# A change to a kernel

A Trainium2 kernel in raw Bass. Each change is traced through the code before it is run; then its result is given, and at the end why.

## The inputs

From the reference program:

~~~python
D_MODEL = 2048
BATCH = 1
SEQ = 512
DEPTH = 1
D_INNER = D_MODEL
GLA_WIDTH = D_INNER // 2
GLA_HEADS = 4
GLA_HEAD_V = GLA_WIDTH // GLA_HEADS
GLA_HEAD_K = GLA_HEAD_V // 2
GLA_KEY_WIDTH = GLA_HEADS * GLA_HEAD_K
GLA_LOWRANK = 16
GLA_TAU = 16.0
HGRN_WIDTH = D_INNER - GLA_WIDTH
HGRN_EXPAND = 128
HGRN_HEADS = HGRN_WIDTH // HGRN_EXPAND
HGRN_HEAD_V = HGRN_WIDTH // HGRN_HEADS
CHUNK = 64
EPS = 1e-6
SPLIT_SIZES = (GLA_KEY_WIDTH, GLA_KEY_WIDTH, GLA_WIDTH, GLA_WIDTH, GLA_LOWRANK,
               HGRN_WIDTH, HGRN_WIDTH, HGRN_WIDTH, HGRN_WIDTH)
D_PROJ = sum(SPLIT_SIZES)
kernel_name = "hymba_gla_hgrn2_parallel_layer"
_drawn_inputs = setup_inputs
def setup_inputs(seed: int = 0) -> dict:
    key = jax.random.key(seed)
    ks = jax.random.split(key, 12)
    f32 = jnp.float32
    x = jax.random.normal(ks[0], (BATCH, SEQ, D_MODEL), f32)
    norm_w = 1.0 + 0.02 * jax.random.normal(ks[1], (DEPTH, D_MODEL), f32)
    w_in = jax.random.normal(ks[2], (DEPTH, D_MODEL, D_PROJ), f32) * D_MODEL ** -0.5
    gla_w_up = jax.random.normal(ks[3], (DEPTH, GLA_LOWRANK, GLA_KEY_WIDTH), f32) * GLA_LOWRANK ** -0.5
    gla_b_up = 0.1 * jax.random.normal(ks[4], (DEPTH, GLA_KEY_WIDTH), f32)
    gla_norm_w = 1.0 + 0.02 * jax.random.normal(ks[5], (DEPTH, GLA_WIDTH), f32)
    hgrn_lb_logits = 0.5 * jax.random.normal(ks[6], (DEPTH + 1, HGRN_WIDTH), f32)
    hgrn_norm_w = 1.0 + 0.02 * jax.random.normal(ks[7], (DEPTH, HGRN_WIDTH), f32)
    w_out = jax.random.normal(ks[8], (DEPTH, D_INNER, D_MODEL), f32) * D_INNER ** -0.5
    final_norm_w = 1.0 + 0.02 * jax.random.normal(ks[9], (D_MODEL,), f32)
    return {"x": x, "norm_w": norm_w, "w_in": w_in, "gla_w_up": gla_w_up,
            "gla_b_up": gla_b_up, "gla_norm_w": gla_norm_w,
            "hgrn_lb_logits": hgrn_lb_logits, "hgrn_norm_w": hgrn_norm_w,
            "w_out": w_out, "final_norm_w": final_norm_w}
def setup_inputs(seed=0):
    import zlib
    import numpy as np
    out = dict(_drawn_inputs(seed))
    spreads = {}
    factors = {'gla_b_up': 3.589, 'gla_norm_w': 7.445, 'hgrn_norm_w': 7.912, 'final_norm_w': 2.786}
    for name, (base, spread) in spreads.items():
        noise = np.random.default_rng([zlib.crc32(name.encode()), seed]).standard_normal(out[name].shape)
        drawn = base * np.exp(spread * noise) if base else spread * noise
        out[name] = __import__('jax').numpy.asarray(drawn.astype(out[name].dtype))
    for name, factor in factors.items():
        out[name] = (out[name] * factor).astype(out[name].dtype)
    return out
~~~

## The kernel

This version passes the check below. Parts that the changes do not touch are left out, as marked.

~~~python
from contextlib import ExitStack
import concourse.bass as bass
from concourse import mybir
ALU = mybir.AluOpType
ACT = mybir.ActivationFunctionType
F32 = mybir.dt.float32
F32R = mybir.dt.float32r
U8 = mybir.dt.uint8
P = 128
T = 512
D = 2048
NT = T // P
KT = D // P
GLA_H, HG_H = 4, 8
LOWRANK = 16
# ... lines 16 to 18 left out
GW = 512
PK = 2
NP = KT // PK
RAW, SPL = 2, 4
LEAD = 3
# ... lines 24 to 42 left out
PRODUCTS = [("Z", "A11"), ("W", "A12"), ("X", "A11"), ("Y", "S1"), ("X", "S2"), ("W", "A22"), ("Y", "S4"), ("X", "S3"),
            ("Z", "S2"), ("Y", "S1"), ("Z", "S3"), ("W", "A22"), ("Y", "S4"), ("X", "A12")]
# ... lines 45 to 56 left out
NPROD = len(PRODUCTS)
QP = 4
NF = NPROD * QP
# ... lines 60 to 64 left out
    def __init__(self, eng, sem, i=0, per=0):
        self.eng, self.sem, self.i, self.per, self.n = eng, sem, i, per, 0
# ... lines 67 to 71 left out
def hymba_kernel(nc, x, norm_w, w_in, gla_w_up, gla_b_up, gla_norm_w, lb_logits, hgrn_norm_w, w_out,
                 final_norm_w, out):
    with ExitStack() as ctx:
# ... lines 75 to 80 left out
        def sem(name):
            return ctx.enter_context(nc.semaphore(name))
        h_hi = sb("h_hi", [P, KT, T], F32R)
        h_lo = sb("h_lo", [P, KT, T], F32R)
        raw = sb("raw", [P, RAW, PK, GW])
        w_hi = sb("w_hi", [P, SPL, PK, GW], F32R)
        w_lo = sb("w_lo", [P, SPL, PK, GW], F32R)
# ... lines 88 to 96 left out
        qe = [sb(f"qe{i}", [P, 3 * P]) for i in range(2)]
        att = sb("att", [P, T])
        state = sb("state", [P, 3 * P])
        vst = [sb(f"vst{i}", [P, NT, P]) for i in range(2)]
        sq_lo = sb("sq_lo", [P, T], F32R)
        dec = sb("dec", [P, 2])
        lrw = sb("lrw", [P, KT, 2 * LOWRANK], F32R)
        reset = sb("reset", [P, T], U8)
        mask0 = sb("mask0", [P, P], U8)
        maskl = [sb(f"mask{s}", [P, T // 2], U8) for s in LV[:-1]]
        ones_r = sb("ones_r", [P, P], F32R)
        ident = sb("ident", [P, P])
        par = sb("par", [P, R_END])
        lb = sb("lb", [P, HG_H])
        oml = sb("oml", [P, HG_H])
        noml = sb("noml", [P, HG_H])
        lbt = sb("lbt", [P, 2 * HG_H])
        cst = sb("cst", [P, 4])
        rsum = sb("rsum", [P, NT])
        rs = sb("rs", [P, 4 * NT])
        sums_at = place["feat"] + 16 * T * 4
        s_hi = nc.alloc_sbuf_tensor_at("s_hi", [P, 3, KT // 2, HT], F32R, offset=sums_at)
# ... lines 119 to 124 stand in the diff
        sc = [ps("sc0"), ps("sc1")]
        po = ps("po")
        st = ps("st")
        side = [sc[0], sc[1], po, st]
        xin = feat[:, 0:16, :].rearrange("p (t a) n -> p t (a n)", t=NT)
        nwb = feat[:, 16:20, :].rearrange("p a n -> p (a n)")
        nrow = val[0:1, 0:2, :].rearrange("p a n -> p (a n)")
        mid = kd[:, 0:P]
        ones = kd[:, 0:P]
        sq_hi = lrw.rearrange("p k r -> p (k r)")
        junk = feat[:, 20:24, :].rearrange("p a n -> p (a n)")
        lr_raw = bcum[:, 0:KT * LOWRANK].rearrange("p (k r) -> p k r", k=KT)
        wup = ex[1]
        lr3 = sq_lo
        wup3 = sq_hi
        prow = ex[3]
        y = [y_low[:, 0, :], y_low[:, 1, :], feat[:, 0:4, :].rearrange("p a n -> p (a n)"),
             feat[:, 4:8, :].rearrange("p a n -> p (a n)")]
        fnb = feat[:, 12:16, :].rearrange("p a n -> p (a n)")
        banks = {"X": main[0:2], "Y": main[2:4], "Z": sc, "W": [po, st]}
        def wslot(q):
            return raw[:, q, :, :] if q < RAW else feat[:, 8 + 2 * (q - RAW):10 + 2 * (q - RAW), :]
        def operand(name, b):
            t = slice(4 * b, 4 * b + 4)
            g, h = slice(8 + 4 * b, 12 + 4 * b), slice(0, HT)
            late = slice(HT, T)
            at = {"A11": (feat[:, t, h], h_hi[:, t, h], h_lo[:, t, h]),
                  "A12": (feat[:, g, h], h_hi[:, g, h], h_lo[:, g, h]),
                  "A22": (feat[:, g, late], h_hi[:, g, late], h_lo[:, g, late]),
                  "S3": (t_sum[:, t, :], h_hi[:, t, late], h_lo[:, t, late]),
                  "S1": (feat[:, t, late], s_hi[:, 0, t, :], s_lo[:, 0, t, :]),
                  "S2": (feat[:, t, h], s_hi[:, 1, t, :], s_lo[:, 1, t, :]),
                  "S4": (feat[:, g, h], s_hi[:, 2, t, :], s_lo[:, 2, t, :])}
            return at[name]
        def stationary(name, k, a):
            ts, late = slice(a * P, (a + 1) * P), slice(HT + a * P, HT + (a + 1) * P)
            if name in ("S1", "S2", "S4"):
                j = ("S1", "S2", "S4").index(name)
                return s_hi[:, j, k, ts], s_lo[:, j, k, ts]
            kt = k + KT // 2 if name in ("A12", "A22") else k
            ts = late if name in ("A22", "S3") else ts
            return h_hi[:, kt, ts], h_lo[:, kt, ts]
        x_in = [sem(f"x_in{t}") for t in range(NT)]
        nw_in = sem("nw_in")
        par_in = sem("par_in")
        lr_in = sem("lr_in")
        up_in = sem("up_in")
        raw_in = [sem(f"raw_in{s}") for s in range(RAW)]
        x2_in = [sem(f"x2_in{t}") for t in range(NT)]
        chain_in = [sem(f"chain_in{q}") for q in range(QP)]
        w_copied = [sem(f"w_copied{i}") for i in range(2 * len(XS))]
# ... lines 176 to 182 stand in the diff
        cst_ok, ones_ok, onesr_ok = sem("cst_ok"), sem("ones_ok"), sem("onesr_ok")
        a_step, v_step, p_step = sem("a_step"), sem("v_step"), sem("p_step")
        lb_arg, z_ok, k_ok, y_fn, ysum, yrt = (sem(n) for n in ("lb_arg", "z_ok", "k_ok", "y_fn", "ysum", "yrt"))
        mid_ok, ln_ok, s_step, norm_ok = sem("mid_ok"), sem("ln_ok"), sem("s_step"), sem("norm_ok")
        sc_seen = sem("sc_seen")
        xss = sem("xss")
        xn_ok = sem("xn_ok")
        xt_ps, xt_hi, xt_lo = sem("xt_ps"), sem("xt_hi"), sem("xt_lo")
        par_ps = sem("par_ps")
        lb_e = sem("lb_e")
        lrw_hi, lrw_ok, lr_ps, lr_ok = sem("lrw_hi"), sem("lrw_ok"), sem("lr_ps"), sem("lr_ok")
        lr_hi = sem("lr_hi")
        z_ps, z_abs = sem("z_ps"), sem("z_abs")
        hi_ok, lo_ok, piece_done = sem("hi_ok"), sem("lo_ok"), sem("piece_done")
        full = sem("full")
        free = [sem(f"free{c}") for c in range(4)]
        g_ok = sem("g_ok")
        gate_ok = sem("gate_ok")
        nb_ps, nb_ok, nb_ok_act, y_sq = sem("nb_ps"), sem("nb_ok"), sem("nb_ok_act"), sem("y_sq")
        arg_ok, exp_ok, kd_ok = sem("arg_ok"), sem("exp_ok"), sem("kd_ok")
        kT_ps, kT_ok, v_ok = sem("kT_ps"), sem("kT_ok"), sem("v_ok")
        lvl_ok, sc_ps, sc_ok = sem("lvl_ok"), sem("sc_ps"), sem("sc_ok")
# ... lines 205 to 207 left out
        yss, yn = sem("yss"), sem("yn")
# ... lines 209 to 212 left out
        def weight_piece(pair, name, q):
# ... lines 214 to 216 left out
            r0, c0 = (kh * KT // 2 + q * PK) * P, pair * D // 2 + nh * GW
            return w_out[r0:r0 + PK * P, c0:c0 + GW].rearrange("(k p) n -> p k n", p=P)
# ... lines 219 to 227 left out
        def _(sp):
            def group(src, col, G, pieces=range(NP)):
                for p in pieces:
# ... lines 231 to 234 left out
                    rows = src[p * PK * P:(p + 1) * PK * P, bass.ds(col, GW)]
# ... lines 236 to 246 left out
            group(w_in, C_GV + GW, G_V + 1)
            with sp.Fori(0, 2) as i:
                group(w_in, i * GW + C_GQ, i + G_A)
            with sp.Fori(0, 2) as i:
                group(w_in, i * GW + C_HQ, i * 2 + G_C)
                group(w_in, i * GW + C_HF, i * 2 + (G_C + 1))
            with sp.Fori(0, 2) as i:
                group(w_in, i * GW + C_HI, i + G_D)
            with sp.Fori(0, 2) as i:
                group(w_in, i * GW + C_GG, i + G_E)
            with sp.Fori(0, 2) as i:
                group(w_in, i * GW + C_HG, i + (G_E + 2))
# ... lines 259 to 261 left out
            for f in range(NF):
                idx, q = f // QP, f % QP
                if idx == 0:
# ... lines 265 to 267 left out
                if idx == 1 and q < RAW:
                    sp.wait_ge(lo_ok, F_N + q + RAW + 1)
                elif idx == 1:
                    sp.wait_ge(op_lo, op_count("S4", 0))
                else:
                    sp.wait_ge(lo_ok, F_N + f - QP + 1)
                pair, name = WEIGHTS[idx]
                if name in XS and q == 0:
                    sp.wait_ge(w_added[pair * len(XS) + XS.index(name)], 16 * QP)
# ... lines 277 to 281 left out
                if f == 22:
                    sp.dma_start(fnb, final_norm_w.partition_broadcast(P)).then_inc(fn_in, 16)
            for j, t in enumerate((2, 3, 0, 1)):
                sp.wait_ge(yn, j + 1)
                sp.dma_start(out[t * P:(t + 1) * P, D // 2:], y[t][:, D // 2:]).then_inc(out_done, 16)
                sp.wait_ge(y_left, j + 1)
                sp.dma_start(out[t * P:(t + 1) * P, 0:D // 2], y[t][:, 0:D // 2]).then_inc(out_done, 16)
            sp.wait_ge(out_done, 2 * 16 * NT)
        @block.gpsimd
        def _(pool):
            n = [0]
            def step(ins):
                n[0] += 1
                ins.then_inc(p_step, 1)
                pool.wait_ge(p_step, n[0])
            step(pool.memset(ones, 1.0))
            pool.sem_inc(ones_ok, 1)
# ... lines 299 to 301 left out
            pool.sem_inc(consts, 1)
# ... lines 303 to 321 left out
            pool.sem_inc(consts, 1)
# ... lines 323 to 326 left out
            for pair in range(2):
                for j, (name, source) in enumerate(COPIED):
                    for q in range(QP):
# ... lines 330 to 332 left out
                for j, (name, source) in enumerate(ADDED):
                    pool.wait_ge(w_copied[pair * len(XS) + j], 16 * QP)
                    if source in XS:
                        pool.wait_ge(w_added[pair * len(XS) + XS.index(source)], 16 * QP)
                    for q in range(QP):
                        pace()
                        pool.dma_start(w_sum[pair, j, q], weight_piece(pair, source, q), accum_op=ALU.add,
                                       max_dma_last_dim=4 * PK * GW).then_inc(
                            w_added[pair * len(XS) + j], 16)
        @block.tensor
        def _(pe):
            def products(p, c, tokens_stationary):
                s = p % SPL
                cs = slice(c * P, (c + 1) * P)
                for kk in range(PK):
                    k = p * PK + kk
                    if tokens_stationary:
                        pairs = [(h_hi[:, k, cs], w_hi[:, s, kk, :]), (h_hi[:, k, cs], w_lo[:, s, kk, :]),
                                 (h_lo[:, k, cs], w_hi[:, s, kk, :])]
                    else:
                        pairs = [(w_hi[:, s, kk, cs], h_hi[:, k, :]), (w_hi[:, s, kk, cs], h_lo[:, k, :]),
                                 (w_lo[:, s, kk, cs], h_hi[:, k, :])]
                    for j, (a, b) in enumerate(pairs):
                        mm = pe.matmul(main[c][:, :], a, b, start=(k == 0 and j == 0), stop=(k == KT - 1 and j == 2))
                if c == 3:
                    mm.then_inc(piece_done, 1)
                elif p == NP - 1:
                    mm.then_inc(full, 1)
# ... lines 361 to 379 left out
            def head_tasks(H, X, nx, at):
                def transposes():
                    pe.wait_ge(kd_ok, H + 1)
                    for c in range(3):
                        mm = pe.transpose(st[:, c * P:(c + 1) * P], kd[:, c * P:(c + 1) * P], ident[:, :])
                    mm.then_inc(kT_ps, 1)
                def level(l):
                    def f():
# ... lines 388 to 392 left out
                        for c in range(NT):
                            mm = pe.matmul(sc[l % 2][0:m, c * w:(c + 1) * w], kl[l % 2][:, c * P:c * P + m],
                                           ql[l % 2][:, c * w:(c + 1) * w], start=True, stop=True)
                        mm.then_inc(sc_ps, 1)
                    return f
                def update(xx):
                    def f():
                        if xx == 0:
                            pe.wait_ge(kT_ok, H + 1)
                        pe.wait_ge(v_ok, X + (xx + 1))
                        for c in range(3):
                            mm = pe.matmul(st[:, c * P:(c + 1) * P], kdT[:, c * P:(c + 1) * P], vst[vs(xx)][:, c, :],
                                           start=True, stop=True)
                        mm.then_inc(u_ps, 1)
                    return f
                def outputs(xx):
                    def f():
                        pe.wait_ge(sc_ok, H * NL + NL)
                        pe.wait_ge(s_ok, X + (xx + 1))
                        if nx == 1:
                            pe.wait_ge(norm_ok, X * 1)
                        for c in range(NT):
                            cs = slice(c * P, (c + 1) * P)
                            mm = pe.matmul(po[:, cs], vst[vs(xx)][:, c, :], att[:, cs], start=True, stop=(c == 0))
                            if c:
                                before = slice((c - 1) * P, c * P)
                                mm = pe.matmul(po[:, cs], state[:, before], qe[at["slot"]][:, before],
                                               start=False, stop=True)
                        mm.then_inc(o_ps, 1)
                    return f
                def meansq(xx):
                    def f():
                        pe.wait_ge(sq_cut, X + (xx + 1))
                        ms = ms_bank(nx)
                        pe.matmul(ms[:, :], ones_r[:, :], sq_hi, start=(xx == 0), stop=False)
                        mm = pe.matmul(ms[:, :], ones_r[:, :], sq_lo[:, :], start=False, stop=(xx == nx - 1))
                        if xx == nx - 1:
                            mm.then_inc(ms_ps, 1)
                    return f
                def vs(xx):
                    return xx if nx == 2 else at["slot"]
                todo = {}
                todo.setdefault(at["T"], []).append(transposes)
                for l in range(NL):
                    todo.setdefault(at["L"][l], []).append(level(l))
                for xx in range(nx):
                    todo.setdefault(at["U"][xx], []).append(update(xx))
                    todo.setdefault(at["O"][xx], []).append(outputs(xx))
                    todo.setdefault(at["M"][xx], []).append(meansq(xx))
# ... lines 442 to 448 left out
            def transposes(t, half):
                pe.wait_ge(xn_ok, 2 * t + half + 1)
                for j in (2 * half, 2 * half + 1):
                    if t:
                        pe.wait_ge(xt_lo, 4 * (t - 1) + j + 1)
                    for k in range(4 * j, 4 * j + 4):
                        mm = pe.transpose(side[j][:, (k % 4) * P:(k % 4 + 1) * P], xin[:, t, k * P:(k + 1) * P],
                                          ident[:, :])
                    mm.then_inc(xt_ps, 1)
# ... lines 458 to 476 left out
            def low_rank():
                pe.wait_ge(lrw_ok, 1)
                for k in range(KT):
                    pe.matmul(st[0:2 * LOWRANK, :], lrw[:, k, :], h_hi[:, k, :], start=(k == 0), stop=False)
                    mm = pe.matmul(st[0:2 * LOWRANK, :], lrw[:, k, :], h_lo[:, k, :], start=False, stop=(k == KT - 1))
                mm.then_inc(lr_ps, 1)
# ... lines 483 to 485 left out
            def decay_inputs():
                pe.wait_ge(lr_ok, 1)
                for h, bank in enumerate(side):
                    pe.matmul(bank[:, :], wup3[0:6 * LOWRANK, h * P:(h + 1) * P], lr3[0:6 * LOWRANK, :],
# ... lines 490 to 493 left out
            filler(8)
            by_tile(0, range(HP), before, after)
            pe.wait_ge(xt_lo, KT)
            group(0, True, {31: [parameters]}, range(HP, NP))
            group(1, True, {8: [low_rank], 16: [decay_inputs]})
            with pe.Fori(0, 2) as i:
                group(i + G_A, False)
            gla_at = dict(slot=0, T=7, L=[9, 11, 12, 14, 15, 17], U=[13, 22], O=[19, 24], M=[22, 27])
            with pe.Fori(0, 2) as i:
                for a in range(2):
                    H = i * 2 + a
                    group(i * 2 + (G_C + a), False, head_tasks(H, H * 2, 2, gla_at))
            def hg_pair(m):
                todo = {}
                for u in range(2):
                    z = 16 * u
                    at = dict(slot=u, T=z, L=[z + q for q in (1, 3, 5, 7, 8, 9)], U=[z + 3], O=[z + 10], M=[z + 14])
                    todo |= head_tasks(m + (GLA_H + u), m + (8 + u), 1, at)
                return todo
            group(G_D, True)
            group(G_D + 1, True, hg_pair(0))
            with pe.Fori(0, 2) as i:
# ... lines 516 to 530 stand in the diff
            pe.wait_ge(norm_ok, 16)
            for idx in range(NPROD):
                name = PRODUCTS[idx][1]
                if idx in (2, 3):
                    for c in (2 * idx - 4, 2 * idx - 3):
                        pe.wait_ge(free[c], G_F)
                if idx in TAKEN_FIRST:
                    pe.wait_ge(taken, TAKEN_FIRST[idx] + 1)
                for q in range(QP):
                    if q % 2 == 0:
                        pe.wait_ge(op_lo, op_count(name, q // 2))
                    pe.wait_ge(lo_ok, F_N + idx * QP + q + 1)
                    if idx < NPROD - 1:
                        out_piece(idx, q).then_inc(piece_done, 1)
# ... lines 545 to 553 stand in the diff
            def split(G, p):
                q = p + LEAD
                if isinstance(G, int) and G * NP + q >= G_END * NP:
                    return
                act.wait_ge(raw_in[q % RAW], G * (NP // RAW * 16) + 16 * (q // RAW + 1))
                if not (isinstance(G, int) and G * NP + q < SPL):
                    act.wait_ge(piece_done, G * NP + (q - SPL + 1))
                act.activation(w_hi[:, q % SPL, :, :], raw[:, q % RAW, :, :], ACT.Copy).then_inc(hi_ok, 1)
            def group(G, tasks, take, first=0):
                for p in range(NP):
                    if p >= first:
                        split(G, p)
                    for f in tasks.get(p, ()):
                        f()
                for c in range(4):
                    wait_bank(act, G, c)
                    take(c)
                for f in tasks.get("end", ()):
                    f()
            def head(H, X, nx, slot, q_tile):
                def e(n_arg, dst, src, scale=1.0):
                    act.wait_ge(arg_ok, H * NARG + n_arg)
                    act.activation(dst, src, ACT.Exp, scale=scale).then_inc(exp_ok, 1)
                def decay():
                    m = X - 8
# ... lines 579 to 588 left out
                def values():
                    for xx in range(nx):
                        col = (X + xx) * P if nx == 2 else (X - 8) * P
# ... lines 592 to 600 left out
                def take(xx):
                    def f():
                        act.wait_ge(o_ps, X + (xx + 1))
                        act.activation(feat[:, q_tile + xx, :], po[:, :], ACT.Copy)
                        act.activation(sq_hi, po[:, :], ACT.Square).then_inc(o_ok, 1)
                        act.wait_ge(o_ok, X + (xx + 1))
                        act.activation(po[:, :], po[:, :], ACT.Square).then_inc(sq_ok, 1)
                    return f
# ... lines 609 to 615 left out
                return dict(decay=decay, early=early, values=values, level=level, keys=keys, take=take, rstd=rstd)
# ... lines 617 to 621 left out
            def squares(t):
                act.wait_ge(x_in[t], 16)
                step(act.activation(junk, xin[:, t, :], ACT.Square, accum_out=rs[:, t:t + 1]))
                step(act.activation(rs[:, t:t + 1], rs[:, t:t + 1], ACT.Sqrt, bias=cst[:, 2:3], scale=1.0 / D))
                act.sem_inc(xss, 1)
# ... lines 627 to 656 left out
            act.sem_inc(lrw_hi, 1)
            act.preload_act_table_set(LNEXP)
            def bounds():
                act.wait_ge(lb_arg, 1)
                step(act.activation(lbt[:, :], lbt[:, :], ACT.Exp))
                act.sem_inc(lb_e, 1)
# ... lines 663 to 670 left out
            def decays():
                for h, bank in enumerate(side):
# ... lines 673 to 676 left out
                    step(act.activation(t, bank[:, :], ACT.Abs, bias=par[:, R_BUP + h:R_BUP + h + 1]))
                    step(act.activation(t, t, ACT.Exp, scale=-1.0))
                    step(act.activation(t, t, ACT.Ln, bias=cst[:, 3:4]))
                    act.sem_inc(z_abs, 1)
# ... lines 681 to 688 left out
            def gla_steps(H):
                h = head(H, H * 2, 2, 0, H * 2)
                lv = h["level"]
                return {0: [h["early"], h["values"]], 1: [lv(1), h["keys"], lv(2)], 2: [lv(3), lv(4), lv(5)],
                        4: [h["take"](0)], 5: [h["take"](1)], 6: [h["rstd"]]}
# ... lines 694 to 700 left out
            def hg_pair(m, more=True):
                hs = [hg_head(m, u) for u in range(3 if more else 2)]
                todo = {}
                for u in range(2):
# ... lines 705 to 707 left out
                    todo[z + 2] = [lv(5)] + [f for x in nxt for f in (x["decay"], x["early"])] + [h["take"](0)]
# ... lines 709 to 726 left out
            def high(name, b):
                def f():
# ... lines 729 to 733 left out
                    value, hi, _ = operand(name, b)
                    act.activation(hi, value, ACT.Copy).then_inc(op_hi, 1)
# ... lines 736 to 739 left out
            def out_split(f):
                if f >= NF:
                    return
                idx, q = f // QP, f % QP
                if idx == 0:
                    act.wait_ge(raw_in[q % RAW], 16 * (F_N // RAW + q // RAW + 1))
                else:
                    act.wait_ge(chain_in[q], 16 * idx)
                act.wait_ge(piece_done, F_N + f - SPL + 1)
                src = raw[:, q % RAW, :, :] if idx == 0 else wslot(q)
                act.activation(w_hi[:, q, :, :], src, ACT.Copy).then_inc(hi_ok, 1)
            def out_squares(t, cols, j, need):
                def f():
                    act.wait_ge(taken, need + 1)
                    step(act.activation(fjunk[:, 0:cols.stop - cols.start], y[t][:, cols], ACT.Square,
                                        accum_out=rs[:, 4 * t + j:4 * t + j + 1]))
                    act.sem_inc(yss, 1)
                return f
            p0, p1, p2 = slice(0, D // 2), slice(D // 2, D), slice(D // 2 + GW, D)
            def last_squares(t):
                def f():
                    if t >= 2:
                        act.wait_ge(taken, 12)
                    else:
                        act.wait_ge(half_taken, t + 1)
                    cols = p1 if t >= 2 else slice(D // 2, D // 2 + GW)
                    step(act.activation(fjunk[:, 0:cols.stop - cols.start], y[t][:, cols], ACT.Square,
# ... lines 767 to 772 stand in the diff
                    act.wait_ge(y_pre, j + 1)
                    step(act.activation(last, last, ACT.Sqrt, bias=rsum[:, t:t + 1], scale=1.0 / D))
                    act.sem_inc(yrt, 1)
                return f
            def scaled(t, j):
                def f():
                    act.wait_ge(y_fn, j + 1)
                    act.activation(y[t][:, p0], y[t][:, p0], ACT.Copy,
                                   scale=rs[:, 4 * t + 2:4 * t + 3]).then_inc(y_left, 1)
                return f
            todo = {0: [high("A12", 1)], 1: [high("S1", 1)], 2: [high("S2", 1)], 3: [high("A22", 1)],
# ... lines 784 to 797 stand in the diff
        def _(dve):
            step = Steps(dve, v_step)
            def split(G, p):
                q = p + LEAD
                if isinstance(G, int) and G * NP + q >= G_END * NP:
                    return
                dve.wait_ge(hi_ok, G * NP + (q + 1))
                dve.tensor_tensor(w_lo[:, q % SPL, :, :], raw[:, q % RAW, :, :], w_hi[:, q % SPL, :, :],
                                  ALU.subtract).then_inc(lo_ok, 1)
            def group(G, tasks, take, first=0):
                for p in range(NP):
                    if p >= first:
                        split(G, p)
                    for f in tasks.get(p, ()):
                        f()
                for c in range(4):
                    wait_bank(dve, G, c)
                    take(c)
                for f in tasks.get("end", ()):
                    f()
            def head(H, X, nx, slot, q_tile, k_tile, g_tile):
                q, k = feat[:, q_tile, :], feat[:, k_tile, :]
                def halves(ap, s):
                    v = ap.rearrange("p (b two s) -> p b two s", two=2, s=s)
                    return v[:, :, 0, :], v[:, :, 1, :]
                def arg(l):
                    s = LV[l - 1]
                    bk, bq = halves(bcum[:, :], s)
                    ek, eq = halves(ex[EXL[l]][:, :], s)
# ... lines 827 to 833 left out
                def scale(l):
                    s = LV[l - 1]
                    dve.wait_ge(exp_ok, H * NEXP + (4 + l))
                    kh, _ = halves(k, s)
                    _, qh = halves(q, s)
                    ek, eq = halves(ex[EXL[l]][:, :], s)
                    keys, _ = halves(kl[l % 2][:, :], s)
                    dve.tensor_tensor(keys, kh, ek, ALU.mult)
                    dve.tensor_tensor(ql[l % 2][:, 0:T // 2].rearrange("p (b s) -> p b s", s=s), qh, eq,
                                      ALU.mult).then_inc(lvl_ok, 1)
                def scores(l):
# ... lines 845 to 847 left out
                    dve.sem_inc(sc_seen, 1)
# ... lines 849 to 853 left out
                    elif l < NL - 1:
                        s, m = LV[l - 1], KEYS[l]
                        _, a = halves(att[0:m, :], s)
# ... lines 857 to 859 left out
                    else:
                        s = P // 2
                        _, a = halves(att[0:s, :], s)
                        got = sc[l % 2][0:s, 0:T // 2].rearrange("p (b s) -> p b s", s=s)
                        dve.tensor_copy(a, got).then_inc(sc_ok, 1)
                def args():
                    if nx == 1:
                        dve.wait_ge(g_ok, X - 7)
                    dve.tensor_tensor_scan(bcum[:, :], reset[:, :], gdec[:, :] if nx == 1 else feat[:, g_tile, :],
                                           0.0, ALU.mult, ALU.add).then_inc(arg_ok, 1)
                def ends():
# ... lines 871 to 875 left out
                    dve.tensor_tensor(mid, b4[:, :, 1], b4[:, :, 2], ALU.add).then_inc(mid_ok, 1)
                    dve.wait_ge(mid_ok, H + 1)
                    dve.scalar_tensor_tensor(out=ex[0][:, :].rearrange("p (b r) -> p b r", r=4),
                                             in0=mid.rearrange("p (b o) -> p b o", o=1).to_broadcast([P, P, 4]),
                                             scalar=-0.5, in1=b4, op0=ALU.mult, op1=ALU.add).then_inc(arg_ok, 1)
                def early():
                    if nx == 1:
                        dve.wait_ge(k_ok, X - 7)
                    dve.wait_ge(exp_ok, H * NEXP + 1)
                    dve.wait_ge(arg_ok, H * NARG + 3)
                    dve.tensor_tensor(kd[:, :], k[:, 0:3 * P], ex[2][:, 0:3 * P], ALU.mult).then_inc(kd_ok, 1)
                    arg(1)
                    dve.wait_ge(exp_ok, H * NEXP + 2)
                    dve.tensor_tensor(qe[slot][:, :], q[:, P:T], ex[3][:, 0:3 * P], ALU.mult)
                    dve.tensor_copy(dec[:, :], ex[3][:, 0:2 * P].rearrange("p (c n) -> p c n", c=2)[:, :, P - 1])
                    dve.wait_ge(exp_ok, H * NEXP + 3)
                    dve.tensor_tensor(kl[0][:, :], k, ex[1][:, :], ALU.mult)
                    dve.wait_ge(exp_ok, H * NEXP + 4)
                    dve.tensor_tensor(ql[0][:, :], q, ex[0][:, :], ALU.mult).then_inc(lvl_ok, 1)
                    arg(2)
                def states(xx):
                    def f():
                        dve.wait_ge(u_ps, X + (xx + 1))
                        dve.tensor_copy(state[:, 0:P], st[:, 0:P]).then_inc(s_step, 1)
                        for c in (1, 2):
                            dve.wait_ge(s_step, (X + xx) * 2 + c)
                            dve.scalar_tensor_tensor(out=state[:, c * P:(c + 1) * P], in0=state[:, (c - 1) * P:c * P],
                                                     scalar=dec[:, c - 1:c], in1=st[:, c * P:(c + 1) * P],
                                                     op0=ALU.mult, op1=ALU.add).then_inc(s_step if c == 1 else s_ok, 1)
                    return f
                def cut(xx):
                    def f():
                        dve.wait_ge(sq_ok, X + (xx + 1))
                        dve.tensor_tensor(sq_lo[:, :], po[:, :], sq_hi, ALU.subtract).then_inc(sq_cut, 1)
                    return f
                def norm():
                    dve.wait_ge(rstd_ok, H + 1)
                    for xx in range(nx):
                        o = feat[:, q_tile + xx, :]
                        dve.scalar_tensor_tensor(out=o, in0=o, scalar=par[:, bass.ds(X + (R_GNW + xx), 1)],
                                                 in1=ms_bank(nx)[:, :], op0=ALU.mult, op1=ALU.mult).then_inc(norm_ok, 1)
# ... lines 917 to 920 left out
            for j, v in enumerate((EPS * 2.0 ** -LN_SHIFT, -0.5 * LN_SHIFT * LN2, EPS, 1.0)):
                step(dve.memset(cst[:, j:j + 1], v))
            dve.sem_inc(cst_ok, 1)
            dve.wait_ge(ones_ok, 1)
            dve.tensor_copy(ones_r[:, :], ones).then_inc(onesr_ok, 1)
            def normalise(t, half):
                h = slice(half * D // 2, (half + 1) * D // 2)
                if half == 0:
                    dve.wait_ge(xss, t + 1)
                    step(dve.reciprocal(rs[:, t:t + 1], rs[:, t:t + 1]))
                dve.scalar_tensor_tensor(out=xin[:, t, h], in0=xin[:, t, h], scalar=rs[:, t:t + 1], in1=nwb[:, h],
                                         op0=ALU.mult, op1=ALU.mult).then_inc(xn_ok, 1)
            def lows(t, js=range(4)):
                for j in js:
                    dve.wait_ge(xt_hi, 4 * t + j + 1)
                    h = (slice(None), slice(4 * j, 4 * j + 4), slice(t * P, (t + 1) * P))
# ... lines 937 to 961 left out
            dve.sem_inc(lrw_ok, 1)
            def values(half):
                def f(c):
                    dve.tensor_copy(val[:, c, bass.ds(half * GW, GW)], main[c][:, :]).then_inc(free[c], 1)
# ... lines 966 to 973 left out
            dve.sem_inc(lb_arg, 1)
            dve.wait_ge(lb_e, 1)
            step(dve.tensor_tensor(oml[:, :], lbt[:, 0:HG_H], lbt[:, HG_H:2 * HG_H], ALU.add))
            step(dve.reciprocal(oml[:, :], oml[:, :]))
            step(dve.tensor_tensor(lb[:, :], lbt[:, 0:HG_H], oml[:, :], ALU.mult))
            step(dve.tensor_scalar(oml[:, :], lb[:, :], -1.0, 1.0, ALU.mult, ALU.add))
            step(dve.tensor_scalar(noml[:, :], lb[:, :], 1.0, -1.0, ALU.mult, ALU.add))
            step(dve.tensor_scalar(lb[:, :], lb[:, :], LB_MIN, None, ALU.max))
            dve.wait_ge(consts, 2)
            def decays():
                for h, bank in enumerate(side):
                    dve.wait_ge(z_abs, h + 1)
                    step(dve.tensor_scalar(gdec[:, :], bank[:, :], par[:, R_BUP + h:R_BUP + h + 1], 0.0, ALU.add,
# ... lines 987 to 989 left out
                    dve.sem_inc(z_ok, 1)
                    step(dve.tensor_scalar(g, g, 1.0 / TAU, G_MIN, ALU.mult, ALU.max))
# ... lines 992 to 1022 left out
            def gates(e):
                def f(c):
# ... lines 1025 to 1027 left out
                    dve.tensor_tensor(o, o, main[c][:, :], ALU.mult).then_inc(free[c], 1)
# ... lines 1029 to 1035 left out
            def low(name, b):
                def f():
                    value, hi, lo = operand(name, b)
                    dve.wait_ge(op_hi, op_count(name, b))
                    dve.tensor_tensor(lo, value, hi, ALU.subtract).then_inc(op_lo, 1)
                return f
            def summed(name, b):
                t, g = slice(4 * b, 4 * b + 4), slice(8 + 4 * b, 12 + 4 * b)
                a11, a21, a12, a22 = feat[:, t, 0:HT], feat[:, t, HT:T], feat[:, g, 0:HT], feat[:, g, HT:T]
                def f():
# ... lines 1046 to 1057 left out
                    else:
                        dve.wait_ge(sum_ok, sum_count("S2", b))
                        dve.wait_ge(op_hi, op_count("A12", b))
                        dve.tensor_tensor(a12, a11, a12, ALU.add).then_inc(sum_ok, 1)
# ... lines 1062 to 1066 left out
            def out_split(f):
                if f >= NF:
                    return
                idx, q = f // QP, f % QP
                src = raw[:, q % RAW, :, :] if idx == 0 else wslot(q)
                dve.wait_ge(hi_ok, F_N + f + 1)
                dve.tensor_tensor(w_lo[:, q, :, :], src, w_hi[:, q, :, :], ALU.subtract).then_inc(lo_ok, 1)
            def take(idx):
                def f():
                    dve.wait_ge(piece_done, F_N + (idx + 1) * QP)
                    if idx:
                        dve.wait_ge(taken, idx)
                    for half, quarter, sign in TAKES[idx]:
                        for a in range(2):
                            t = 2 * half + a
                            if idx < 8:
                                dve.wait_ge(x2_in[t], 16)
                            o = y[t][:, quarter * GW:(quarter + 1) * GW]
                            mm = dve.tensor_tensor(o, o, banks[PRODUCTS[idx][0]][a][:, :],
                                                   ALU.add if sign > 0 else ALU.subtract)
                    mm.then_inc(taken, 1)
                return f
            p0, p1, p2 = slice(0, D // 2), slice(D // 2, D), slice(D // 2 + GW, D)
            pq = slice(D // 2, D // 2 + GW)
            def weigh(t, cols, n):
                def f():
                    dve.wait_ge(fn_in, 16)
                    dve.wait_ge(yss, n)
                    step(dve.tensor_tensor(y[t][:, cols], y[t][:, cols], fnb[:, cols], ALU.mult))
                return f
            def pre(t, n):
                def f():
                    dve.wait_ge(yss, n)
                    a = rs[:, 4 * t:4 * t + 1]
# ... lines 1101 to 1112 stand in the diff
                    step(dve.tensor_tensor(y[t][:, cols], y[t][:, cols], fnb[:, cols], ALU.mult))
                return f
            def inverse(t, j):
                def f():
                    last = rs[:, 4 * t + 2:4 * t + 3]
                    dve.wait_ge(yrt, j + 1)
                    step(dve.reciprocal(last, last))
                    dve.sem_inc(y_fn, 1)
# ... lines 1121 to 1145 stand in the diff
    import concourse.bacc as bacc
    from concourse.bass_utils import run_bass_kernel_spmd
    given = {
        "x": np.asarray(x).reshape(T, D), "norm_w": np.asarray(norm_w).reshape(D),
        "w_in": np.asarray(w_in)[0], "gla_w_up": np.asarray(gla_w_up)[0],
        "gla_b_up": np.asarray(gla_b_up).reshape(GLA_H, P), "gla_norm_w": np.asarray(gla_norm_w).reshape(8, P),
        "lb_logits": np.asarray(hgrn_lb_logits).reshape(2 * HG_H, P),
        "hgrn_norm_w": np.asarray(hgrn_norm_w).reshape(HG_H, P), "w_out": np.asarray(w_out)[0],
        "final_norm_w": np.asarray(final_norm_w),
    }
    nc = bacc.Bacc("TRN2", target_bir_lowering=False, num_devices=1)
    arrays, args = {}, {}
    for name, a in given.items():
        a = np.ascontiguousarray(a)
        arrays[f"in_{name}"] = a
        args[name] = nc.dram_tensor(f"in_{name}", a.shape, mybir.dt.from_np(a.dtype), kind="ExternalInput").ap()
    args["out"] = nc.dram_tensor("out_y", (T, D), F32, kind="ExternalOutput").ap()
    hymba_kernel(nc, **args)
    r = run_bass_kernel_spmd(nc, [arrays], core_ids=[0])
    return r.results[0]["out_y"].reshape(1, T, D)
~~~

## The check

Each version is built for the chip and then run in the instruction-level simulator with its race detector on. The run must end, and the outputs must be finite and agree with the reference within bounds. A version can fail by a data race, a semaphore race, a deadlock, NaN or inf, wrong values, a read of memory that it has not written, or a refusal by the build. The simulator fills memory that was never written with NaN and refuses most reads of bytes that still belong to an earlier tile.

## Change 1, to the kernel above

~~~diff
--- before.py
+++ after.py
@@ -119,6 +119,7 @@
         s_lo = nc.alloc_sbuf_tensor_at("s_lo", [P, 3, KT // 2, HT], F32R, offset=sums_at + 3 * KT * HT * 2)
         t_sum = nc.alloc_sbuf_tensor_at("t_sum", [P, KT // 2, HT], F32, offset=sums_at + 5 * KT * HT * 2)
         y_low = nc.alloc_sbuf_tensor_at("y_low", [P, 2, D], F32, offset=sums_at + 6 * KT * HT * 2)
+        y_w = nc.alloc_sbuf_tensor_at("y_w", [P, 2, GW], F32, offset=sums_at)
         fjunk = nc.alloc_sbuf_tensor_at("fjunk", [P, D // 2], F32, offset=place["sq_lo"])
         w_sum = nc.dram_tensor("w_sum", (2, len(XS), QP, P, PK, GW), F32, kind="Internal").ap()
         main = [ps(f"main{c}") for c in range(4)]
@@ -176,7 +177,7 @@
         w_added = [sem(f"w_added{i}") for i in range(2 * len(XS))]
         sum_ok, op_hi, op_lo = sem("sum_ok"), sem("op_hi"), sem("op_lo")
         half_done, taken, half_taken = sem("half_done"), sem("taken"), sem("half_taken")
-        y_pre, y_left = sem("y_pre"), sem("y_left")
+        y_pre, y_left, half_sum = sem("y_pre"), sem("y_left"), sem("half_sum")
         fn_in = sem("fn_in")
         out_done = sem("out_done")
         consts = sem("consts")
@@ -516,15 +517,15 @@
                 group(i + G_E, False, hg_pair(i * 2 + 2))
             group(G_E + 2, False, hg_pair(6))
             group(G_E + 3, False)
-            def out_piece(idx, q, halves=(0, 1)):
+            def out_piece(idx, q, halves=(0, 1), cols=slice(0, GW), other=None):
                 bank, name = PRODUCTS[idx]
                 for kk in range(PK):
                     k = q * PK + kk
                     for a in halves:
                         hi, lo = stationary(name, k, a)
-                        for j, (left, right) in enumerate(((hi, w_hi[:, q, kk, :]), (hi, w_lo[:, q, kk, :]),
-                                                           (lo, w_hi[:, q, kk, :]))):
-                            mm = pe.matmul(banks[bank][a][:, :], left, right,
+                        for j, (left, right) in enumerate(((hi, w_hi[:, q, kk, cols]), (hi, w_lo[:, q, kk, cols]),
+                                                           (lo, w_hi[:, q, kk, cols]))):
+                            mm = pe.matmul(banks[other or bank][a][:, cols], left, right,
                                            start=(k == 0 and j == 0 and idx not in ADDS_ON),
                                            stop=(k == KT // 2 - 1 and j == 2), skip_group_check=True)
                 return mm
@@ -545,9 +546,11 @@
                     else:
                         mm = out_piece(idx, q, (0,))
             mm.then_inc(half_done, 1)
-            for q in range(QP):
-                mm = out_piece(NPROD - 1, q, (1,))
-            mm.then_inc(half_done, 1)
+            for bank, cols in (("X", slice(0, GW // 2)), ("W", slice(GW // 2, GW))):
+                pe.wait_ge(taken, 12)
+                for q in range(QP):
+                    mm = out_piece(NPROD - 1, q, (1,), cols, bank)
+                mm.then_inc(half_done, 1)
         @block.scalar
         def _(act):
             step = Steps(act, a_step)
@@ -767,6 +770,12 @@
                                         accum_out=rs[:, 4 * t + 2:4 * t + 3]))
                     act.sem_inc(ysum, 1)
                 return f
+            def late_squares(n):
+                cols = slice(D // 2 + n * GW // 2, D // 2 + (n + 1) * GW // 2)
+                act.wait_ge(half_taken, n + 2)
+                step(act.activation(fjunk[:, 0:GW // 2], y[1][:, cols], ACT.Square,
+                                    accum_out=rs[:, 7 - n:8 - n]))
+                act.sem_inc((half_sum, ysum)[n], 1)
             def root(t, j):
                 def f():
                     last = rs[:, 4 * t + 2:4 * t + 3]
@@ -784,14 +793,18 @@
                     5: [high("S4", 1)], 30: [out_squares(0, p0, 0, 6)], 31: [out_squares(1, p0, 0, 6)],
                     34: [out_squares(2, p0, 0, 7)], 35: [out_squares(3, p0, 0, 7)],
                     40: [lambda: act.preload_act_table_set("sqrt_and_others")],
-                    49: [last_squares(2), last_squares(3)], 50: [root(2, 0), root(3, 1)], 51: [scaled(2, 0)],
-                    52: [scaled(3, 1)], 53: [out_squares(0, p2, 1, 12), out_squares(1, p2, 1, 12)]}
+                    49: [last_squares(2), last_squares(3)], 50: [root(2, 0), root(3, 1)],
+                    53: [out_squares(0, p2, 1, 12), out_squares(1, p2, 1, 12), scaled(2, 0), scaled(3, 1)]}
             for f in range(LEAD, NF + LEAD):
                 out_split(f)
                 for g in todo.get(f - LEAD, ()):
                     g()
             for t in range(2):
-                last_squares(t)()
+                if t == 0:
+                    last_squares(0)()
+                else:
+                    late_squares(0)
+                    late_squares(1)
                 root(t, t + 2)()
                 scaled(t, t + 2)()
         @block.vector
@@ -1101,12 +1114,14 @@
                     if t < 2:
                         step(dve.tensor_tensor(a, a, rs[:, 4 * t + 1:4 * t + 2], ALU.add))
                     step(dve.tensor_scalar(rsum[:, t:t + 1], a, 1.0 / D, EPS, ALU.mult, ALU.add))
-                    dve.sem_inc(y_pre, 1)
-                return f
-            def last_take(t):
-                dve.wait_ge(half_done, t + 1)
+                    if t != 1:
+                        dve.sem_inc(y_pre, 1)
+                return f
+            def last_take(t, n=0, cols=slice(0, GW)):
+                o = y[t][:, D // 2 + cols.start:D // 2 + cols.stop]
+                dve.wait_ge(half_done, t + n + 1)
                 dve.wait_ge(taken, NPROD - 1)
-                dve.tensor_tensor(y[t][:, pq], y[t][:, pq], banks["X"][t][:, :], ALU.add).then_inc(half_taken, 1)
+                dve.tensor_tensor(o, o, banks["XW"[n]][t][:, cols], ALU.add).then_inc(half_taken, 1)
             def last_weigh(t, j, cols):
                 def f():
                     dve.wait_ge(ysum, j + 1)
@@ -1121,25 +1136,48 @@
                 return f
             def scaled(t):
                 def f():
-                    dve.tensor_scalar(y[t][:, p1], y[t][:, p1], rs[:, 4 * t + 2:4 * t + 3], None,
-                                      ALU.mult).then_inc(yn, 1)
-                return f
+                    by = rs[:, 4 * t + 2:4 * t + 3]
+                    if t < 2:
+                        dve.tensor_scalar(y[t][:, pq], y_w[:, t, :], by, None, ALU.mult)
+                        dve.tensor_scalar(y[t][:, p2], y[t][:, p2], by, None, ALU.mult).then_inc(yn, 1)
+                    else:
+                        dve.tensor_scalar(y[t][:, p1], y[t][:, p1], by, None, ALU.mult).then_inc(yn, 1)
+                return f
+            def weigh_beside(t, n=0, cols=slice(0, GW)):
+                at = slice(D // 2 + cols.start, D // 2 + cols.stop)
+                dve.wait_ge(half_taken, t + n + 1)
+                step(dve.tensor_tensor(y_w[:, t, cols], y[t][:, at], fnb[:, at], ALU.mult))
+            def pre_late():
+                dve.wait_ge(half_sum, 1)
+                step(dve.scalar_tensor_tensor(out=rsum[:, 1:2], in0=rs[:, 7:8], scalar=1.0 / D, in1=rsum[:, 1:2],
+                                              op0=ALU.mult, op1=ALU.add))
+                dve.sem_inc(y_pre, 1)
             todo = {0: [low("A12", 1), summed("S1", 1)], 1: [summed("S2", 1)], 2: [low("S1", 1)], 3: [low("S2", 1)],
                     4: [summed("S4", 1)], 5: [low("A22", 1)], 6: [low("S4", 1)],
                     33: [weigh(0, p0, 1)], 34: [weigh(1, p0, 2)], 37: [weigh(2, p0, 3), pre(2, 3)],
                     38: [weigh(3, p0, 4), pre(3, 4)],
                     50: [last_weigh(2, 0, p1), inverse(2, 0), inverse(3, 1)], 51: [last_weigh(3, 1, p1)],
-                    52: [scaled(2), scaled(3)], 53: [pre(0, 6), pre(1, 6), weigh(0, p2, 5), weigh(1, p2, 6)]}
+                    52: [scaled(2)], 53: [weigh(0, p2, 5), scaled(3), pre(0, 6), pre(1, 6)]}
             for f in range(LEAD, NF + LEAD):
+                if f == NF - 1:
+                    take(NPROD - 2)()
                 out_split(f)
-                if f >= QP + LEAD and (f - LEAD) % QP == 0:
+                if f >= QP + LEAD and (f - LEAD) % QP == 0 and f < NF - 1:
                     take((f - LEAD) // QP - 1)()
                 for g in todo.get(f - LEAD, ()):
                     g()
             for t in range(2):
-                last_take(t)
+                if t == 0:
+                    last_take(0)
+                    weigh_beside(0)
+                    weigh(1, p2, 6)()
+                else:
+                    for n, cols in enumerate((slice(0, GW // 2), slice(GW // 2, GW))):
+                        last_take(1, n, cols)
+                        weigh_beside(1, n, cols)
+                        if n == 0:
+                            pre_late()
                 inverse(t, t + 2)()
-                last_weigh(t, t + 2, pq)()
                 scaled(t)()
 def kernel(x, norm_w, w_in, gla_w_up, gla_b_up, gla_norm_w, hgrn_lb_logits, hgrn_norm_w, w_out, final_norm_w):
     import numpy as np
~~~

### Trace

1. Diff in order.
   - `y_w` [P,2,512] F32 is placed at `sums_at`.
   - Semaphore `half_sum` is added.
   - `out_piece` gains `cols` and `other`.
   - The last PE product's half 1 is split: columns 0:256 into X[1] and 256:512 into W[1] (`st`), with a wait on `taken` and an increment of `half_done` for each.
   - ACT gains `late_squares`, writing rs columns 7 and 6. `scaled(2)`/`scaled(3)` move from keys 51/52 to key 53. The tail changes for t=1.
   - DVE: `pre` skips `y_pre` for t=1, `last_take` gains n and cols, and `scaled` reads `y_w` for t<2. `weigh_beside` and `pre_late` are new, `take(12)` moves ahead of `out_split(55)`, and the tail is reordered.

2. Bytes of `y_w`. It spans 2*512*4 = 4096 bytes per partition from `sums_at`. With HT = 256, `s_hi` is 3*8*256*4 = 24576 bytes, so `y_w` covers `s_hi[:, 0, 0:4, :]`, part of S1. `s_lo` starts at +24576, `t_sum` at +40960 and `y_low` at +49152; none is touched. y[2], y[3], `wslot` and `fnb` use feat tiles 0 to 15, below `sums_at`. Could S1 still be read? Its last product is idx 9. The first write of `y_w` follows `dve.wait_ge(half_taken, t + n + 1)`, which follows `last_take(0)`, which waits `half_done` 1 from a matmul of idx 13. The Trainium skill's TensorE page says matmuls start and complete in program order, so idx 9 has finished reading. The write and read of `s_hi` in `high`/`low` for S1 precede idx 9 through `op_lo`. The alias is dead by then.

3. PE last product. NPROD = 14, and idx 13 is ("X","A12"). Half 0 writes main[0], then `half_done` becomes 1. The first trip of the new loop has bank "X", cols 0:256, a=1, writing main[1]; the second has "W", cols 256:512, writing `st` bytes 1024 to 2047. Each trip has exactly one k=0, j=0 matmul. Does it carry start? `ADDS_ON` is left out. `last_take` adds the bank to y[t] after earlier X products were already taken, and only an overwriting product makes that sum right for the old X[1] as well. The flag is therefore set, and it clears the written bits of each fresh bank. Columns outside the half are not read afterwards.

4. Is W free? Its last product is idx 11, read by `take(11)`, whose last instruction brings `taken` to 12. `pe.wait_ge(taken, 12)` waits for that. `take(12)` reads Y only. The weights come from slots q=0..3, all of which the half-0 loop has waited for with `lo_ok`; no f beyond 55 overwrites them. A bank collision is the next question: DVE reads main[1] while PE writes `st`, and reads main[0] while PE writes main[1]. The banks differ each time.

5. `half_done` and `half_taken` counts. PE brings `half_done` to 1, 2, 3. `last_take(0)` waits 1, `last_take(1,0)` waits 2, `last_take(1,1)` waits 1+1+1 = 3. `half_taken` goes to 1, 2, 3; `weigh_beside` waits 1, 2, 3 in step; `late_squares(0)` waits 2 and `late_squares(1)` waits 3. Each semaphore has one incrementing engine.

6. Moved `take(12)`. The loop runs f = 3..58 and NF-1 = 55. At f=55 `take(12)` runs, then `out_split(55)`, and `f < NF - 1` prevents a second take. For f=51, (51-3)/4-1 = 11, so `take(11)` stays. `take(12)` waits `piece_done` F_N+52, and PE needs `lo_ok` F_N+52, which DVE produced at f=51. ACT's `out_split(55)` itself waits F_N+52. No cycle is formed.

7. Moved key 53 on ACT (f=56). `out_squares(0,p2,1,12)` waits `taken` 13, delivered by DVE at f=55, and brings `yss` to 5, then 6. Then `scaled(2,0)` and `scaled(3,1)` wait `y_fn` 1 and 2, incremented by DVE `inverse` at key 50 (f=53), which in turn waits `yrt` 1 and 2 from ACT key 50. DVE at key 53 waits `yss` 5 in `weigh(0,p2,5)` and 6 in `pre(0,6)`, `pre(1,6)`. ACT reaches both with nothing pending on DVE.

8. `yn` order: `scaled(2)` gives 1, `scaled(3)` 2, `scaled(0)` 3, `scaled(1)` 4, matching SP's t order (2,3,0,1). For t<2 only the second `tensor_scalar` increments. Could the DMA see an unfinished first one? The PSUM page of the Trainium skill calls VectorE's queue strict FIFO, and the VectorE page says the next op does not start until the pipe empties; the second completion therefore follows the first.

9. Statistics for t=1. `late_squares(0)` writes `rs[:, 7:8]`, an otherwise unused column in a 16-column tile; `late_squares(1)` writes `rs[:, 6:7]`, which is `last` for t=1. Is column 7 written before being read? `accum_out` delivers it, the step waits, `half_sum` becomes 1, and `pre_late` waits for it. `pre(1,6)` stepped `rsum[:, 1:2]` earlier. The sum is column 4 (p0) plus column 5 (p2) in rsum, plus column 7 in `pre_late`, plus column 6 in `root`, each scaled by 1/D and with EPS once. All 2048 columns are counted once.

10. `y_pre`: `pre(2)` 1, `pre(3)` 2, `pre(0)` 3, `pre(1)` none, `pre_late` 4. `root(0,2)` waits 3 and `root(1,3)` waits 4. With column 0 read as bias while DVE writes column 1, the bytes are disjoint.

11. Tail walked for deadlock. DVE: `last_take(0)`, `weigh_beside(0)`, `weigh(1,p2,6)`, `inverse(0,2)` waiting `yrt` 3. ACT: `last_squares(0)` at `half_taken` 1, `root(0,2)`, `yrt` 3, `scaled(0,2)` at `y_fn` 3. DVE then: `last_take(1,0)`, `weigh_beside`, `pre_late` waiting `half_sum`; ACT's `late_squares(0)` has `half_taken` 2 and supplies it. DVE takes n=1, `half_taken` is 3, ACT squares, `root(1,3)`, `yrt` 4, DVE inverse, scale. Every wait is met.

12. Removed `last_weigh(t, t + 2, pq)` carried a wait on `ysum` 3 and 4 that protected y[t] from overwrite while ACT squared it. Now y[t][pq] is overwritten in `scaled`, after `inverse` waits `yrt` t+3, which follows ACT's stepped squares. `y_w` reads follow stepped writes. `fnb` was waited for through `fn_in` in earlier `weigh` calls on DVE. For p2, `weigh(1,p2,6)` comes after `yss` 6.

13. Legality. New DVE ops have at most one PSUM input, all operands start at partition 0 and offsets are word aligned. The 256-column matmuls stay within one bank. Names resolve: `pq`, `fnb` and `weigh` exist where used.

14. Weighing. No step leaves an open fault. The riskiest access is PE's write into `st` for the last quarter, closed by `pe.wait_ge(taken, 12)`; next is `y_w` over `s_hi`, closed by the `half_done` to `half_taken` chain. The residual doubt is in the left-out `ADDS_ON` and `TAKES`. The forecast is a pass.

Verdict before the run: it passes the check (chance of passing: 90 in 100).

### Result

The version passed the check. It also gave the right result on a Trainium2 chip.

## Why change 1 passed

A near version failed with a data race:

~~~text
PsumBankConflict: PSUM bank conflict (core 0): DVE READ(main1) and the earlier PE WRITE(main1) both use PSUM bank 1, partitions 0-31, and nothing orders them: the earlier instruction is PE instruction #4023 and engine DVE is only synchronized with PE instructions through #3999.
Prior Instruction I-4540 :  PE Matmult out=[dt.float32@main1_set+256:[[512, 128], [1, 256]]] in=[dt.float32r@w_hi_set+3840:[[4096, 128], [1, 256]], dt.float32r@h_lo_set+7808:[[8192, 128], [1, 128]]] start_tensor_calc=False stop_tensor_calc=True tile_size=(128, 128) tile_position=(0, 0)  update:S[half_done]++1
[cut]
~~~

From that version to this one:

~~~diff
--- before.py
+++ after.py
@@ -518,5 +518,5 @@
             group(G_E + 2, False, hg_pair(6))
             group(G_E + 3, False)
-            def out_piece(idx, q, halves=(0, 1), cols=slice(0, GW)):
+            def out_piece(idx, q, halves=(0, 1), cols=slice(0, GW), other=None):
                 bank, name = PRODUCTS[idx]
                 for kk in range(PK):
@@ -526,5 +526,5 @@
                         for j, (left, right) in enumerate(((hi, w_hi[:, q, kk, cols]), (hi, w_lo[:, q, kk, cols]),
                                                            (lo, w_hi[:, q, kk, cols]))):
-                            mm = pe.matmul(banks[bank][a][:, cols], left, right,
+                            mm = pe.matmul(banks[other or bank][a][:, cols], left, right,
                                            start=(k == 0 and j == 0 and idx not in ADDS_ON),
                                            stop=(k == KT // 2 - 1 and j == 2), skip_group_check=True)
@@ -547,7 +547,8 @@
                         mm = out_piece(idx, q, (0,))
             mm.then_inc(half_done, 1)
-            for cols in (slice(0, GW // 2), slice(GW // 2, GW)):
+            for bank, cols in (("X", slice(0, GW // 2)), ("W", slice(GW // 2, GW))):
+                pe.wait_ge(taken, 12)
                 for q in range(QP):
-                    mm = out_piece(NPROD - 1, q, (1,), cols)
+                    mm = out_piece(NPROD - 1, q, (1,), cols, bank)
                 mm.then_inc(half_done, 1)
         @block.scalar
@@ -1121,5 +1122,5 @@
                 dve.wait_ge(half_done, t + n + 1)
                 dve.wait_ge(taken, NPROD - 1)
-                dve.tensor_tensor(o, o, banks["X"][t][:, cols], ALU.add).then_inc(half_taken, 1)
+                dve.tensor_tensor(o, o, banks["XW"[n]][t][:, cols], ALU.add).then_inc(half_taken, 1)
             def last_weigh(t, j, cols):
                 def f():
~~~

The risky point is DVE adding one 256-column half of the last product while PE writes the other. In the near version both halves went to `banks["X"][1]`, main1. DVE waited for `half_done` 2, then read main1. The prior instruction named is a PE write to `main1_set+256` with `update:S[half_done]++1`. PE #4023 comes 24 matmuls after #3999, exactly one half: 4 pieces × 2 `kk` × 3 products. So DVE was ordered behind the first half only, and nothing ordered its read against the second half's writes to the same bank.

Disjoint columns do not help. The PSUM page says engines must be kept apart by bank and quadrant, not by address, and the message applies the same rule to partitions 0-31.

Here `("W", slice(GW // 2, GW))` with `banks[other or bank][a][:, cols]` sends the second half to `st`, and `banks["XW"[n]][t][:, cols]` reads it there. DVE reads main1 while PE writes `st`; `st` is read only after `half_done` 3. Reusing `st` needs its last reader finished: `take(11)` reads W, and `pe.wait_ge(taken, 12)` follows its increment. Whether that wait is redundant beside left-out lines such as `TAKEN_FIRST` is not run.

The chip run also gave the right result.

The trace in hindsight. The forecast was right. Step 4 decided it: "The banks differ each time", together with the `taken` 12 wait; step 5's counts 1, 2, 3 recount correctly.

Step 8's "the second completion therefore follows the first" rests on the strict FIFO of the PSUM page, not on the VectorE page, which calls that DRAIN "not a data-visibility fence" and says a next op that is not held starts earlier. The simulator accepted the order of the two scalings.

Step 3 infers the start flag from the unseen `ADDS_ON` and from takes it cannot see; the right values settle that doubt, since `st` held an old W product.

To carry over. When a PSUM result is split so that one half is read while the other is written, check that the halves lie in different banks (or at least different quadrants), since disjoint columns are not enough, and that a borrowed bank's last reader has been waited for.
